# A change to a kernel

A Trainium2 kernel in raw Bass. Each change is traced through the code before it is run; then its result is given, and at the end why.

## The inputs

From the reference program:

~~~python
D_MODEL = 1024
BATCH = 1
SEQ = 1024
DEPTH = 1
DEC_BATCH = 1
DEC_SEQ = 512
PAST_LEN = 128
D_MIX = D_MODEL
HEAD_DIM = 64
CONV_W = 3 * D_MIX // 8
FOURIER_W = D_MIX // 4
SGU_W = D_MIX - CONV_W - FOURIER_W
CONV_HEADS = CONV_W // HEAD_DIM
FOURIER_GROUPS = FOURIER_W // HEAD_DIM
SGU_HEADS = SGU_W // HEAD_DIM
CONV_K = 3
CHUNK = 128
IN_W = 3 * CONV_W + FOURIER_W + 2 * SGU_W
SPLITS = (CONV_W, 2 * CONV_W, 3 * CONV_W, 3 * CONV_W + FOURIER_W, 3 * CONV_W + FOURIER_W + SGU_W)
N_EXPERTS = 16
CAPACITY_FACTOR = 2
D_EXPERT = D_MODEL
N_MOD = 6
EPS = 1e-6
kernel_name = 'hybrid_parallel_conv_fourier_sgu_ec_moe_encoder'
_drawn_inputs = setup_inputs
def setup_inputs(seed: int = 0) -> dict:
    key = jax.random.key(seed)
    ks = jax.random.split(key, 24)
    nrm = jax.random.normal
    f32 = jnp.float32
    return {
        'x_prompt': nrm(ks[0], (BATCH, SEQ, D_MODEL), f32),
        'x_sample': nrm(ks[1], (DEC_BATCH, DEC_SEQ, D_MODEL), f32),
        'c_prompt': nrm(ks[2], (BATCH, D_MODEL), f32),
        'c_sample': nrm(ks[3], (DEC_BATCH, D_MODEL), f32),
        'w_ada': nrm(ks[4], (DEPTH, D_MODEL, N_MOD * D_MODEL), f32) * (0.5 * D_MODEL ** -0.5),
        'b_ada': nrm(ks[5], (DEPTH, N_MOD * D_MODEL), f32) * 0.02,
        'g_mix': 1.0 + 0.02 * nrm(ks[6], (DEPTH, D_MODEL), f32),
        'w_in': nrm(ks[7], (DEPTH, D_MODEL, IN_W), f32) * D_MODEL ** -0.5,
        'conv_w': nrm(ks[8], (DEPTH, CONV_K, CONV_W), f32) * CONV_K ** -0.5,
        'g_sgu': 1.0 + 0.02 * nrm(ks[9], (DEPTH, SGU_W), f32),
        'w_spatial': nrm(ks[10], (DEPTH, SGU_HEADS, CHUNK, CHUNK), f32) * CHUNK ** -0.5,
        'b_spatial': 1.0 + 0.02 * nrm(ks[11], (DEPTH, SGU_HEADS, CHUNK), f32),
        'g_grp': 1.0 + 0.02 * nrm(ks[12], (DEPTH, D_MIX), f32),
        'w_out': nrm(ks[13], (DEPTH, D_MIX, D_MODEL), f32) * D_MIX ** -0.5,
        'g_ffn': 1.0 + 0.02 * nrm(ks[14], (DEPTH, D_MODEL), f32),
        'w_router': nrm(ks[15], (DEPTH, D_MODEL, N_EXPERTS), f32) * D_MODEL ** -0.5,
        'w_gate': nrm(ks[16], (DEPTH, N_EXPERTS, D_MODEL, D_EXPERT), f32) * D_MODEL ** -0.5,
        'w_up': nrm(ks[17], (DEPTH, N_EXPERTS, D_MODEL, D_EXPERT), f32) * D_MODEL ** -0.5,
        'w_down': nrm(ks[18], (DEPTH, N_EXPERTS, D_EXPERT, D_MODEL), f32) * D_EXPERT ** -0.5,
        'g_final': 1.0 + 0.02 * nrm(ks[19], (D_MODEL,), f32),
    }
def setup_inputs(seed=0):
    import zlib
    import numpy as np
    out = dict(_drawn_inputs(seed))
    spreads = {}
    factors = {'g_mix': 5.952,
     'g_sgu': 8.0,
     'b_spatial': 8.0,
     'g_grp': 8.0,
     'g_ffn': 8.0,
     'g_final': 2.829}
    for name, (base, spread) in spreads.items():
        noise = np.random.default_rng([zlib.crc32(name.encode()), seed]).standard_normal(out[name].shape)
        drawn = base * np.exp(spread * noise) if base else spread * noise
        out[name] = __import__('jax').numpy.asarray(drawn.astype(out[name].dtype))
    for name, factor in factors.items():
        out[name] = (out[name] * factor).astype(out[name].dtype)
    return out
~~~

## The kernel

This version passes the check below. Parts that the changes do not touch are left out, as marked.

~~~python
import numpy as np
import concourse.bass as bass
from concourse import mybir
P = 128
D = 1024
KB = D // P
W = (1024, 512)
BASE = (0, W[0])
TOK = sum(W)
NT = TOK // P
GT = 4
GW = GT * P
# ... lines 13 to 21 left out
NE = 16
CAP_P, CAP_S = 2 * W[0] // NE, 2 * W[1] // NE
CAP = CAP_P + CAP_S
CAPS = (CAP_P, CAP_S)
# ... lines 26 to 28 left out
CW = 256
N_CH = 12
RAW = 4
SPL = 6
# ... lines 33 to 43 left out
BLOCKS = (range(0, 3), range(3, 5), range(5, 8))
SPLIT_ORDER = [b for k in NORMS for b in BLOCKS[k]]
ROUTER = {2: (("tokens", 5), ("blocks", 6)), 3: (("logits", 6),), 4: (("tokens", 6), ("blocks", 7)), 5: (("logits", 7),),
# ... lines 47 to 51 left out
def z_steps(s):
    order = ["zf0", "zf1", "zv0", "ab0", "zv1", "vt0", "zv2", "vt1", "zu0", "vt2", "zu1", "zu2", "zc0", "sv0", "za0", "zb0",
             "zc1", "za1", "ssq2", "zb1", "zc2", "za2", "zb2"]
    out, blocks, ada = [], 0, 0
    for name in order:
        step = (name[:-1], int(name[-1]))
        out.append(step)
        if step[0] in COL:
            blocks += 1
            for _ in range(2 if s == 0 and blocks >= len(FIRST) else 0):
# ... lines 62 to 81 left out
def bank_events():
# ... lines 83 to 116 left out
    for s in range(2):
        for n, (kind, i) in enumerate(z_steps(s)):
# ... lines 119 to 141 left out
            for what, t in ROUTER.get(n, ()) if s else ():
                if what == "tokens":
                    job("lt", 0, t)
                if what == "blocks":
# ... lines 146 to 172 left out
                    job("ssq", s, 0)
            if t == 0:
                job("ssq", s, 1)
            if t >= 2 and (s, t) != (1, TL[1] - 1):
                job("lg", s, t - 2)
        if s == 0:
            x_blocks(1, 0, 0, 4)
            for kind, i in FIRST:
                opened(kind, 1, i, 0)
            x_blocks(1, 0, 4, KB)
            for kind, i in FIRST:
                filled(kind, 1, i, 0)
    job("lt", 1, 1)
    job("lg", 1, 2)
    job("lt", 1, 2)
    router_blocks(1, 3)
    job("lg", 1, 3)
# ... lines 190 to 196 stand in the diff
def drainer_of(key):
    name = key[0]
    if name in ("adam", "mod", "ada"):
        return "dve_mod"
    if name == "ssq":
        return "dve_sums"
    if name == "h2T" and key[1] and key[2] in (TL[1] - 3, TL[1] - 2):
        return "act"
    if name in ("hT", "h2T"):
        return "act" if key[3] % 2 == 0 else "dve"
    if name == "ab":
        return "dve" if key[3] else "act"
    if name == "out":
        return "act" if key[3] == NORMS[0] and key[1:3] != (1, TL[1] - 1) else "dve"
    return "act" if name in ("zc", "zf", "zu", "zv", "vt", "lg", "even") else "dve"
ADA_HALF = {("adam", 0): 0, ("mod", 0): 1, ("adam", 1): 0, ("mod", 1): 1, ("ada", 0): 0, ("ada", 1): 1, ("ada", 2): 0,
            ("ada", 3): 1}
def bank_plan(events):
    home, before, user, now_open, left = {}, {}, {}, set(), {b: -1 for b in range(8)}
    last_ada = max(n for n, (what, key) in enumerate(events) if key in ADA_HALF)
    for n, (what, key) in enumerate(events):
# ... lines 218 to 220 left out
        elif key[0] == "xe":
# ... lines 222 to 234 left out
def dft_constants():
# ... lines 236 to 240 left out
        both = np.stack([np.cos(ang), -np.sin(ang)], 3) / np.sqrt(s * HD)
# ... lines 242 to 247 left out
    return {"dft_0": seq(W[0]), "dft_1": seq(W[1]), "dft_head": head.astype(np.float32),
            "ident": np.eye(P, dtype=np.float32)}
def encoder_kernel(nc, a, y_p, y_s):
    K = 1024
# ... lines 252 to 300 left out
    raw = at("raw", 0, [RAW, KB * CW])
    xe = at("xe", 32 * K, [2, D])
    xT = at("xT", 40 * K, [KB, 2 * CAP], F32R)
    hid = at("hid", 52 * K, [FB, 2 * CAP], F32R)
    whi = at("whi", 64 * K, [SPL, KB * CW], F32R)
    wlo = at("wlo", 112 * K, [SPL, KB * CW], F32R)
    gu_l = at("gu_l", 160 * K, [2, 2, CAP])
    gu = at("gu", 163 * K, [2, 2, CAP])
    sg = at("sg", 166 * K, [2, CAP])
    hidf = at("hidf", 167.5 * K, [2, CAP])
# ... lines 311 to 325 left out
    ident = small("ident_sb", [P])
# ... lines 327 to 357 left out
    ps = nc.alloc_psum_tensor("ps", [P, 8, GW], F32)
# ... lines 359 to 369 left out
    home, before = bank_plan(events)
# ... lines 371 to 383 left out
    def bank(*key):
        return ps[:, home[key], :]
    def ada_bank(*key):
        return bank(*key)[:, AW * ADA_HALF[key]:AW * (ADA_HALF[key] + 1)]
# ... lines 388 to 431 left out
    xe_in, scattered = sems("xe_in", "scattered")
# ... lines 433 to 443 left out
    w_hi, w_split = sems("w_hi", "w_split")
    t_filled, t_hi, t_lo = sems("t_filled", "t_hi", "t_lo")
    gu_filled, lo_copied, gu_summed = sems("gu_filled", "lo_copied", "gu_summed")
    silu_done, hid_done, hid_hi, hid_lo = sems("silu_done", "hid_done", "hid_hi", "hid_lo")
    d_used, ysl_copied, ye_sum, ye_ready, ye_free = sems("d_used", "ysl_copied", "ye_sum", "ye_ready", "ye_free")
    gate_cur, idx_cur, first_rows, prompt_in, prompt_hi, prompt_lo = sems(
        "gate_cur", "idx_cur", "first_rows", "prompt_in", "prompt_hi", "prompt_lo")
    ssf_ready, var_f, std_f, rsf_ready, fin_ready = sems("ssf_ready", "var_f", "std_f", "rsf_ready", "fin_ready")
    accg_in, rows_sum, ssr_ready, var_r, std_r, rows_ready, rows_out, root_set = sems(
        "accg_in", "rows_sum", "ssr_ready", "var_r", "std_r", "rows_ready", "rows_out", "root_set")
    x_of = (a["x_prompt"][0], a["x_sample"][0])
    seq_of = [0] * TL[0] + [1] * TL[1]
    def x_rows(tt):
        s = seq_of[tt]
        return x_of[s][P * (tt - T0[s]):P * (tt - T0[s] + 1), :]
    def out_rows(tt):
        s = seq_of[tt]
        return (y_p, y_s)[s][0, P * (tt - T0[s]):P * (tt - T0[s] + 1), :]
    w_in, w_ada, w_out = a["w_in"][0], a["w_ada"][0], a["w_out"][0]
    w_g = a["w_gate"][0].rearrange("e (k p) f -> e p k f", p=P)
    w_u = a["w_up"][0].rearrange("e (k p) f -> e p k f", p=P)
# ... lines 465 to 470 stand in the diff
            src = (w_g, w_u)[j % 2][e, :, :, CW * (j // 2):CW * (j // 2 + 1)]
            dst = slot.rearrange("p (k f) -> p k f", k=KB)
        else:
            src = w_d[e, :, 2 * (j - 8):2 * (j - 8) + 2, :]
            dst = slot.rearrange("p (k f) -> p k f", k=2)
        eng.dma_start(dst, src).then_inc(raw_in[j % RAW], 16)
    with nc.Block() as block:
        @block.sync
        def _(sp):
            for name, at_row, n in (("c_prompt", V_C, 8), ("c_sample", V_C + 8, 8), ("g_mix", V_GMIX, 8),
                                    ("g_grp", V_GGRP, 8), ("g_sgu", V_GSGU, 3)):
                sp.dma_start(rows[at_row:at_row + n, :], a[name].rearrange("a (b n) -> (a b) n", n=P)
                             ).then_inc(rows_in, 16)
            sp.dma_start(rows[V_CONV:V_CONV + 9, :], a["conv_w"].rearrange("a k (b n) -> (a k b) n", n=P)
                         ).then_inc(rows_in, 16)
            def load_stream(n):
                c = stream[n]
# ... lines 488 to 571 left out
            with sp.Fori(0, NE - 1) as e:
                for j in range(N_CH):
                    sp.wait_ge(w_split, e * N_CH + (j + 1))
# ... lines 575 to 579 left out
            for j in range(N_CH - RAW):
                sp.wait_ge(w_split, (NE - 1) * N_CH + j + 1)
# ... lines 582 to 585 left out
            sp.wait_ge(t_filled, NE * 4)
            for tt in range(NT):
                if 2 <= tt < 10 and tt % 2 == 0:
                    sp.wait_ge(w_split, (NE - 1) * N_CH + 8 + tt // 2)
# ... lines 590 to 598 left out
        def _(pool):
# ... lines 600 to 622 left out
            def gather(e, copies):
# ... lines 624 to 627 left out
                pool.indirect_dma_start(xe[:, 0, :], None, h2_d, bass.IndirectOffsetOnAxis(ap=icur[:, 0:1], axis=0)
                                        ).then_inc(xe_in, 16)
                pool.indirect_dma_start(xe[:, 1, 0:D // 2], None, h2_half,
# ... lines 631 to 635 left out
                pool.wait_ge(ye_ready, e * 3 + 3)
                pool.sem_inc(pool_tick, 1)
                pool.indirect_dma_start(acc_d, bass.IndirectOffsetOnAxis(ap=iscat[:, 0:1], axis=0), ye[:, 0, :],
                                        None, compute_op=ALU.add).then_inc(scattered, 16)
                pool.indirect_dma_start(acc_d, bass.IndirectOffsetOnAxis(ap=iscat[0:CAP_S, 1:2], axis=0),
                                        ye[0:CAP_S, 1, :], None, compute_op=ALU.add).then_inc(scattered, 16)
                pool.wait_ge(scattered, e * 32 + 32)
                pool.nop().then_inc(ye_free, 1)
            pool.wait_ge(routed, 3)
            wait_filled(pool, "out", 1, TL[1] - 1, 1, 1)
            for i in range(GT):
                pool.wait_ge(h2_out[i], 16 * TL[0] // GT)
            pool.tensor_copy(icur[:, 0:1], rowg[:, 0, 0:1]).then_inc(idx_cur, 1)
            pool.wait_ge(idx_cur, 1)
            pool.indirect_dma_start(xe[:, 0, :], None, h2_d[0:W[0], :],
                                    bass.IndirectOffsetOnAxis(ap=icur[:, 0:1], axis=0)).then_inc(xe_in, 16)
            for i in range(2):
                pool.wait_ge(x2_out[i], 16 * NT // 2)
# ... lines 654 to 659 stand in the diff
            pool.wait_ge(routed, 7)
            with pool.Fori(0, NE - 1) as e:
                pool.wait_ge(t_filled, e * 4 + 4)
                gather(e + 1, e * 2 + 2)
                scatter(e, e * 2 + 3)
            pool.tensor_copy(iscat[:, :], rowid[:, :, NE - 1:NE].rearrange("p a b -> p (a b)")).then_inc(idx_cur, 1)
            pool.wait_ge(gu_filled, NE * FB)
            pool.wait_ge(idx_cur, NE * 2)
            pool.indirect_dma_start(accg[:, 0, :], None, acc_d, bass.IndirectOffsetOnAxis(ap=iscat[:, 0:1], axis=0)
                                    ).then_inc(accg_in, 16)
            pool.indirect_dma_start(accg[0:CAP_S, 1, :], None, acc_d,
                                    bass.IndirectOffsetOnAxis(ap=iscat[0:CAP_S, 1:2], axis=0)).then_inc(accg_in, 16)
            pool.wait_ge(fin_out, 16 * NT)
            pool.wait_ge(rows_ready, 1)
            pool.indirect_dma_start(y_p[0], bass.IndirectOffsetOnAxis(ap=iscat[:, 0:1], axis=0), ye[:, 0, :], None
                                    ).then_inc(rows_out, 16)
            pool.wait_ge(rows_ready, 2)
            pool.indirect_dma_start(y_s[0], bass.IndirectOffsetOnAxis(ap=rowy[0:CAP_S, 0:1], axis=0),
                                    ye[0:CAP_S, 1, :], None).then_inc(rows_out, 16)
        @block.scalar
        def _(act):
# ... lines 681 to 689 left out
            def split_hi(c):
# ... lines 691 to 704 left out
                act.activation(dst, wraw[:, n % RS, :], ACT.Copy).then_inc(ws_hi, 1)
# ... lines 706 to 713 left out
            act.dma_start(ident[:, :], a["ident"]).then_inc(small_in, 16)
# ... lines 715 to 720 left out
            act.activation(silw[:, :, 0:2], silc[:, :].rearrange("p (s k) -> p k s", s=2), ACT.Copy
# ... lines 722 to 732 left out
            def hT_drains(s, g, pairs):
                act.wait_ge(gsm_ready, 2 if pairs.stop <= 2 else 4)
                cols = slice(GW * g, GW * (g + 1))
                for i in pairs:
# ... lines 737 to 741 left out
                    step(act.activation(tmp, bank("hT", s, g, 2 * i), ACT.Identity, bias=shift_of(s, 2 * i),
                                        scale=scale_of(s, 2 * i)))
                    after_step()
                    drain(act.activation(hT[s][:, 0, 2 * i, cols], tmp, ACT.Copy), "hT", s, g, 2 * i)
                    act.wait_ge(ht_mod, n + 1)
                    act.activation(hT[s][:, 0, 2 * i + 1, cols], ht_d[s][n % 2][:, :], ACT.Copy).then_inc(hT_hi, 1)
            def router_step(n):
                for what, t in ROUTER.get(n, ()):
                    if what == "blocks":
# ... lines 751 to 755 left out
            def squares(s, k, blocks):
                for b in blocks:
# ... lines 758 to 765 left out
            def mixers(s):
# ... lines 767 to 770 left out
                for g in range(NG[s]):
                    cols = slice(GW * g, GW * (g + 1))
                    for kind, i in FIRST:
                        wait_filled(act, kind, s, i, g)
                        drain(act.activation(zfT[s][:, i, cols], bank(kind, s, i, g), ACT.Copy), kind, s, i, g)
                for n, (kind, i) in enumerate(z_steps(s)):
# ... lines 777 to 785 left out
                    for g in range(NG[s]):
                        cols = slice(GW * g, GW * (g + 1))
                        if kind == "zc":
# ... lines 789 to 791 left out
                            drain(act.activation(zca[s][:, cols], bank("zc", s, i, g), ACT.Copy), "zc", s, i, g)
                        if kind == "zu":
# ... lines 794 to 797 left out
                            drain(act.activation(Y[s][:, 5 + i, cols], bank("zu", s, i, g), ACT.Gelu_apprx_tanh),
                                  "zu", s, i, g)
                        if kind == "zv":
# ... lines 801 to 804 left out
                            drain(act.activation(vF[s][:, m % 2, :], bank("zv", s, i, g), ACT.Gelu_apprx_tanh),
                                  "zv", s, i, g)
                        if kind == "vt":
# ... lines 808 to 810 left out
                            drain(act.activation(v[s][:, GT * g:GT * (g + 1), P * i:P * (i + 1)],
                                                 bank("vt", s, i, g).rearrange("p (a n) -> p a n", a=GT), ACT.Copy),
                                  "vt", s, i, g)
                    if kind == "ab":
                        if s:
                            act.wait_ge(h2_ready, T0[1])
                        for c in range(TL[s] // 2):
                            wait_filled(act, "ab", s, c, 0)
                            drain(act.activation(AB[s][:, c, 1, :, :, :].rearrange("p a b c -> p (a b c)"),
                                                 bank("ab", s, c, 0), ACT.Copy), "ab", s, c, 0)
# ... lines 821 to 833 left out
            def y_split_hi(s, blocks):
                for b in blocks:
                    act.activation(Yhl[s][:, :, b, 0, :], Y[s][:, b, :].rearrange("p (g n) -> p g n", n=GW), ACT.Copy,
                                   scale=VT[:, V_GGRP + b:V_GGRP + b + 1]).then_inc(y_hi, 1)
            def mixers_end(s):
# ... lines 839 to 850 left out
                for fb in range(2):
                    wait_filled(act, "even", s, fb)
                    drain(act.activation(Y[s][:, 3 + fb, half:2 * half].rearrange("p (k q) -> p q k", q=2),
                                         bank("even", s, fb)[:, 0:half].rearrange("p (q k) -> p q k", q=2), ACT.Copy),
# ... lines 855 to 863 left out
            def h2T_drain(s, t):
                for half in range(2):
# ... lines 866 to 869 left out
                    drain(act.activation(h2T[:, GT * half:GT * (half + 1), :].rearrange("p b n -> p (b n)"),
                                         bank("h2T", s, t, half), ACT.Copy), "h2T", s, t, half)
# ... lines 872 to 886 left out
            def lg_drain(s, t):
                wait_filled(act, "lg", s, t)
                wait_lgt_free(act, s, t)
                drain(act.activation(lgT[:, :], bank("lg", s, t)[:, 0:P], ACT.Copy), "lg", s, t)
            def residual(s):
                act.wait_ge(ones_set, 2)
                for t in range(TL[s]):
# ... lines 894 to 896 left out
                    for h in range(2) if tt < NT - 1 else ():
# ... lines 898 to 903 left out
                        drain(act.activation(x2[:, tt % 2, GW * h:GW * (h + 1)], bank("out", s, t, NORMS[0], h), ACT.Copy,
# ... lines 905 to 939 left out
                for g in range(NG[0]):
                    hT_drains(0, g, range(2 * half, 2 * half + 2))
                if not half:
                    split_next()
            mixers(0)
            mixers_end(0)
            residual(0)
            mixers(1)
            mixers_end(1)
            residual(1)
            softmax_exp(1)
            def split(e, j, free=None):
                act.wait_ge(raw_in[j % RAW], e * (16 * N_CH // RAW) + 16 * (j // RAW + 1))
                if free:
                    act.wait_ge(*free)
                act.activation(whi[:, j % SPL, :], raw[:, j % RAW, :], ACT.Copy).then_inc(w_hi, 1)
            def first_tokens_hi():
# ... lines 957 to 965 stand in the diff
                    act.activation(xT[:, k:k + 5:4, 0:CAP],
                                   ps[:, k, 0:2 * CAP].rearrange("p (a n) -> p a n", a=2), ACT.Copy).then_inc(t_hi, 1)
            def hidden_hi(e, f):
                act.wait_ge(hid_done, e * FB + (f + 1))
                act.activation(hid[:, f, 0:CAP], hidf[:, f % 2, :], ACT.Copy).then_inc(hid_hi, 1)
            def final_square(t):
                act.wait_ge(fin_in[t], 16)
                if t:
                    act.wait_ge(ssf_ready, t)
                else:
                    act.wait_ge(ye_sum, NE)
                act.activation(ysl[:, :], fin[t][:, :], ACT.Square, accum_out=ssf[:, t:t + 1]).then_inc(ssf_ready, 1)
            def final_rsqrt(n):
                first, end = FIN_GROUPS[n]
                act.wait_ge(var_f, n + 1)
                act.activation(rsf[:, first:end], rsf[:, first:end], ACT.Sqrt).then_inc(std_f, 1)
            def expert(e, last=False):
                for f in range(FB):
                    b = 2 * (f % 2)
                    act.wait_ge(gu_filled, e * FB + (f + 1))
                    act.activation(gu_l[:, f % 2, :, :], ps[:, b:b + 2, CAP:2 * CAP], ACT.Copy).then_inc(lo_copied, 1)
                    if f:
                        hidden_hi(e, f - 1)
                    split(e, f + 4)
# ... lines 990 to 1003 left out
                if not last:
                    for i in range(2):
                        split(e + 1, i)
                    tokens_hi(e + 1)
                    for i in range(2):
                        split(e + 1, 2 + i, (d_used, e * 4 + (i + 1)))
                act.wait_ge(d_used, e * 4 + 4)
                act.activation(ysl[0:CAP_S, :].rearrange("p (a n) -> p a n", a=2), ps[CAP_S:2 * CAP_S, 6:8, :],
                               ACT.Copy).then_inc(ysl_copied, 1)
# ... lines 1013 to 1016 left out
            for i in range(2):
                split(0, i)
            first_tokens_hi()
            for i in range(2, 4):
                split(0, i)
# ... lines 1022 to 1031 left out
        def _(pe):
            order = [0]
            def open_bank(*key):
                assert events[order[0]] == ("open", key), (key, events[order[0]])
                order[0] += 1
                if before[key]:
                    wait_drained(pe, *before[key])
                return bank(*key)
# ... lines 1040 to 1045 left out
            def ada_mix(half):
                open_bank("adam", half)
# ... lines 1048 to 1053 left out
            def mod_columns(half):
                open_bank("mod", half)
                wait_drained(pe, "adam", half)
                for m in range(2):
                    tr = pe.transpose(ada_bank("mod", half)[:, P * m:P * (m + 1)], stage_m[:, half, P * m:P * (m + 1)],
                                      ident[:, :])
                fill(tr, "mod", half)
            def ada(c):
                n, k = c // KB, c % KB
                if k == 0:
                    open_bank("ada", n)
# ... lines 1065 to 1075 left out
            def x_blocks(s, g, first, end):
                pe.wait_ge(xn_ready, T0[s] + GT * (g + 1))
                for b in range(first, end):
                    out = open_bank("hT", s, g, b)
                    for t in range(GT):
                        tr = pe.transpose(out[:, P * t:P * (t + 1)], xg[s][:, g, t, P * b:P * (b + 1)], ident[:, :])
# ... lines 1082 to 1086 left out
            def z_first(s, g, i):
                if i == 0:
                    for kind, b in FIRST:
                        open_bank(kind, s, b, g)
                wait_pair(s, g, i)
                for k in (2 * i, 2 * i + 1):
                    for kind, b in FIRST:
# ... lines 1094 to 1096 left out
                        for w, h in ((0, 0), (0, 1), (1, 0)):
                            ins = mm(bank(kind, s, b, g), slot_of(c)[:, w, P * k:P * (k + 1)],
# ... lines 1099 to 1101 left out
            def w_in_block(s, kind, i):
                c = ("wi", s, kind, i)
                out = [open_bank(kind, s, i, g) for g in range(NG[s])]
# ... lines 1105 to 1114 left out
            def mixers(s):
                for i in range(KB // 2):
                    wait_pair(s, NG[s] - 1, i)
                for n, (kind, i) in enumerate(z_steps(s)):
# ... lines 1119 to 1123 left out
                    elif kind == "vt":
                        for g in range(NG[s]):
                            wait_drained(pe, "zv", s, i, g)
                            out = open_bank("vt", s, i, g)
                            for t in range(GT):
                                tr = pe.transpose(out[:, P * t:P * (t + 1)],
                                                  vF[s][:, (NG[s] * i + g) % 2, P * t:P * (t + 1)], ident[:, :])
                            fill(tr, "vt", s, i, g)
                    elif kind == "ab":
                        for g in range(NG[s]):
                            wait_drained(pe, "zf", s, 1, g)
                        for c in range(TL[s] // 2):
                            par, u = divmod(c, TL[s] // 4)
                            for half in range(2):
                                first = par + 2 * P * u + half * (W[s] // 2)
                                out = open_bank("ab", s, c, half)
# ... lines 1140 to 1148 left out
                    for what, t in ROUTER.get(n, ()) if s else ():
                        if what == "tokens":
                            router_tokens(0, t)
                        if what == "blocks":
# ... lines 1153 to 1157 left out
            def square_sums(s, k):
                pe.wait_ge(sq_added, 5 * s + {2: 2, 0: 4, 1: 5}[k])
                pe.wait_ge(ones_set, 1)
                out = open_bank("ssq", s, k)
# ... lines 1162 to 1164 left out
            def gating(s):
                pe.wait_ge(v_ready, T0[s] + TL[s])
                wait_drained(pe, "wsp", 1)
                for i in range(3):
                    for g in range(NG[s]):
                        out = open_bank("sv", s, i, g)
# ... lines 1171 to 1177 left out
            def sequence_dft(s):
                half, quarter, chunks = W[s] // 2, W[s] // 4, TL[s] // 4
                for par, name in enumerate(("even", "odd")):
                    out = [open_bank(name, s, fb) for fb in range(2)]
# ... lines 1182 to 1196 left out
            def w_out_tile(s, t):
                tile = slice(P * (t % GT), P * (t % GT + 1))
                for k in NORMS:
# ... lines 1200 to 1202 left out
                    blocks = BLOCKS[k]
                    out = [open_bank("out", s, t, k, h) for h in range(2)]
                    if t == 0:
                        pe.wait_ge(y_lo, KB * s + (6, 8, 3)[k])
                        if s == 0:
                            pe.wait_ge(ws_lo, max(split_n["wo", b] for b in blocks) + 1)
                    for b in blocks:
                        for y, w in ((0, 0), (0, 1), (1, 0)):
                            for h in range(2):
                                last = b == blocks[-1] and y == 1
                                ins = mm(out[h], Yhl[s][:, t // GT, b, y, tile], wo[:, b, w, GW * h:GW * (h + 1)],
                                         b == blocks[0] and y == w == 0, last)
# ... lines 1215 to 1218 left out
            def router_blocks(s, t):
                for half in range(2):
# ... lines 1221 to 1224 left out
                    out = open_bank("h2T", s, t, half)
                    for b in range(GT):
                        col = P * (GT * half + b)
                        tr = pe.transpose(out[:, P * b:P * (b + 1)], h2[:, t % GT, col:col + P], ident[:, :])
                    fill(tr, "h2T", s, t, half)
            def router_logits(s, t):
                out = open_bank("lg", s, t)
# ... lines 1232 to 1238 left out
            def router_tokens(s, t):
                out = open_bank("lt", s, t)
# ... lines 1241 to 1243 left out
            def affinity_rows(s):
                pe.wait_ge(aff_ready, s + 1)
                for g in range(NG[s]):
                    out = open_bank("aff", s, g)
                    for t in range(GT):
                        tr = pe.transpose(out[0:NE, P * t:P * (t + 1)], affm[s][:, GT * g + t, :], ident[:, :])
                    fill(tr, "aff", s, g)
            def index_columns(s):
                pe.wait_ge(topk_ready, s + 1)
                out = open_bank("idx", s)
                cap = CAPS[s]
                pe.transpose(out[0:cap, 0:NE], vals[0:NE, 0:cap], ident[0:NE, 0:NE])
                fill(pe.transpose(out[:, NE:2 * NE], idxf[0:NE, 0:P], ident[0:NE, 0:NE]), "idx", s)
            pe.wait_ge(rows_in, 16 * 6)
            pe.wait_ge(small_in, 16 * 2)
            out = open_bank("vec")
            fill(pe.transpose(out[:, 0:V_N], rows[0:V_N, :], ident[0:V_N, 0:V_N]), "vec")
            pe.wait_ge(wsp_in, 16)
            for n, heads in enumerate((range(4), range(4, N_SGU))):
                out = open_bank("wsp", n)
                for i, h in enumerate(heads):
                    tr = pe.transpose(out[:, P * i:P * (i + 1)], wsp6[:, h, :], ident[:, :])
# ... lines 1266 to 1304 left out
                        z_first(1, 0, i)
                        if i < 2:
                            x_blocks(1, 0, 2 * i + 4, 2 * i + 6)
            router_tokens(1, 1)
            router_logits(1, 2)
            router_tokens(1, 2)
            router_blocks(1, 3)
            router_logits(1, 3)
            router_tokens(1, 3)
            affinity_rows(1)
            def first_tokens():
                for k in range(4):
                    open_bank("xe", k)
                    pe.wait_ge(xe_in, 16)
                    for i in range(2):
                        cols = slice(P * (k + 4 * i), P * (k + 4 * i + 1))
                        tr = pe.transpose(ps[:, k, CAP * i:CAP * i + CAP_P], xe[:, 0, cols], ident[:, :])
                    tr.then_inc(prompt_in, 1)
# ... lines 1323 to 1331 stand in the diff
                for k in range(4):
                    for i in range(2):
                        cols = slice(P * (k + 4 * i), P * (k + 4 * i + 1))
                        pe.transpose(ps[:, k, CAP * i:CAP * i + CAP_P], xe[:, 0, cols], ident[:, :])
                    both = ps[:, k, 0:2 * CAP].rearrange("p (a n) -> p a n", a=2)[:, :, CAP_P:CAP]
                    pe.transpose(both, xe[:, 1, P * k:P * (k + 1)], ident[:, :]).then_inc(t_filled, 1)
            def product(out, slot, f):
                for k in range(KB):
                    w = slice(CW * k + P * (f % 2), CW * k + P * (f % 2) + P)
                    if k:
                        pe.matmul(out[:, 0:CAP], wlo[:, slot, w], xT[:, k, 0:CAP], start=False, stop=False,
                                  skip_group_check=True)
                    mm = pe.matmul(out[:, 0:2 * CAP], whi[:, slot, w], xT[:, k, :], start=k == 0, stop=k == KB - 1,
                                   skip_group_check=True)
                    if not k:
                        pe.matmul(out[:, 0:CAP], wlo[:, slot, w], xT[:, k, 0:CAP], start=False, stop=False,
                                  skip_group_check=True)
                return mm
            def down(e, k):
                for f in (2 * k, 2 * k + 1):
                    part = slice(0, CAP_P), slice(2 * CAP - CAP_P, 2 * CAP)
                    start, stop = f == 0, f == FB - 1
                    for n in range(2):
                        w = slice(D * (f % 2) + GW * n, D * (f % 2) + GW * (n + 1))
                        pe.matmul(ps[:, 4 + n, :], hid[:, f, part[0]], whi[:, (8 + k) % SPL, w], start=start, stop=False)
                        pe.matmul(ps[:, 4 + n, :], hid[:, f, part[0]], wlo[:, (8 + k) % SPL, w], start=False, stop=False)
                    for n in range(2):
                        w = slice(D * (f % 2) + GW * n, D * (f % 2) + GW * (n + 1))
                        pe.matmul(ps[:, 4 + n, :], hid[:, f, part[1]], whi[:, (8 + k) % SPL, w], start=False, stop=stop)
                    both = hid[:, f, CAP_P:CAP_P + 2 * CAP_S]
                    for n in range(2):
                        w = slice(D * (f % 2) + GW * n, D * (f % 2) + GW * (n + 1))
                        pe.matmul(ps[:, 6 + n, :], both, whi[:, (8 + k) % SPL, w], start=start, stop=False)
                        mm = pe.matmul(ps[:, 6 + n, :], both, wlo[:, (8 + k) % SPL, w], start=False, stop=stop)
                mm.then_inc(d_used, 1)
            def expert(e, last=False):
                for f in range(FB):
                    c, b = f // 2, 2 * (f % 2)
                    if f == 0:
                        pe.wait_ge(t_lo, e * 4 + 4)
                    if f >= 2:
                        pe.wait_ge(gu_summed, e * FB + (f - 1))
                    if f % 2 == 0:
                        pe.wait_ge(w_split, e * N_CH + (2 * c + 1))
                    product(ps[:, b, :], 2 * c % SPL, f)
                    if f % 2 == 0:
                        pe.wait_ge(w_split, e * N_CH + (2 * c + 2))
                    product(ps[:, b + 1, :], (2 * c + 1) % SPL, f).then_inc(gu_filled, 1)
                for k in range(4):
                    pe.wait_ge(w_split, e * N_CH + (9 + k))
# ... lines 1382 to 1394 left out
        def _(dve):
# ... lines 1396 to 1403 left out
            def split_lo(c):
                dve.wait_ge(ws_hi, split_n[c] + 1)
                pair_of = wo[:, c[1], :, :] if c[0] == "wo" else slot_of(c)
                dve.tensor_tensor(pair_of[:, 1, :], wraw[:, raw_n[c] % RS, :], pair_of[:, 0, :].bitcast(F32),
                                  ALU.subtract).then_inc(ws_lo, 1)
# ... lines 1409 to 1417 left out
            step(dve.tensor_tensor(sel[:, :], ident[:, 0:NE], ident[:, 32:32 + NE], ALU.add))
            for j in (2, 3):
                after_step()
                ins = dve.tensor_tensor(sel[:, :], sel[:, :], ident[:, 32 * j:32 * j + NE], ALU.add)
                step(ins) if j < 3 else ins.then_inc(sel_ready, 1)
            wait_filled(dve, "vec")
            drain(dve.tensor_copy(VT[:, :], bank("vec")[:, 0:V_N]), "vec")
# ... lines 1425 to 1441 left out
            def hT_drains(s, g, pairs):
                cols = slice(GW * g, GW * (g + 1))
                for i in pairs:
# ... lines 1445 to 1447 left out
                    dve.tensor_scalar(tmp, bank("hT", s, g, b), scale_of(s, b), shift_of(s, b),
                                      ALU.mult, ALU.add).then_inc(ht_mod, 1)
                    wait_drained(dve, "hT", s, g, b - 1)
                    dve.tensor_tensor(hT[s][:, 1, b - 1, cols], ht_a[s][n % 2][:, :],
                                      hT[s][:, 0, b - 1, cols].bitcast(F32), ALU.subtract).then_inc(hT_lo, 1)
                    dve.wait_ge(hT_hi, n + 1)
                    drain(dve.tensor_tensor(hT[s][:, 1, b, cols], tmp, hT[s][:, 0, b, cols].bitcast(F32),
                                            ALU.subtract), "hT", s, g, b)
# ... lines 1456 to 1483 left out
            def ab_drains(s):
                for c in range(TL[s] // 2):
# ... lines 1486 to 1488 left out
                    step(dve.tensor_tensor(both[0], both[1], bank("ab", s, c, 1), ALU.add))
                    after_step()
                    drain(dve.tensor_tensor(both[1], both[1], bank("ab", s, c, 1), ALU.subtract), "ab", s, c, 1)
# ... lines 1492 to 1497 left out
            def rs_var(s, k):
                tiles = slice(T0[s], T0[s] + TL[s])
                wait_filled(dve, "ssq", s, k)
                drain(dve.tensor_scalar(rsy[:, tiles, k], bank("ssq", s, k)[:, 0:TL[s]],
# ... lines 1502 to 1508 left out
            def mixers(s, between):
# ... lines 1510 to 1513 left out
                for n, (kind, i) in enumerate(z_steps(s)):
# ... lines 1515 to 1524 left out
                    for g in range(NG[s]):
                        cols = slice(GW * g, GW * (g + 1))
                        if kind == "za":
                            wait_filled(dve, "za", s, i, g)
                            wait_drained(dve, "zc", s, i, g)
                            drain(dve.tensor_tensor(zca[s][:, cols], bank("za", s, i, g), zca[s][:, cols], ALU.mult),
                                  "za", s, i, g)
                        if kind == "zb":
                            wait_filled(dve, "zb", s, i, g)
                            drain(dve.tensor_tensor(Y[s][:, i, cols], bank("zb", s, i, g), cv[s][:, cols], ALU.mult),
# ... lines 1535 to 1553 left out
            def gating(s):
                dve.wait_ge(bsp_in, 16 * N_SGU)
                for i in range(3):
                    for g in range(NG[s]):
# ... lines 1558 to 1561 left out
                        step(dve.scalar_tensor_tensor(
                            out=svt[:, :].rearrange("p (a n) -> p a n", a=GT),
                            in0=bank("sv", s, i, g).rearrange("p (a n) -> p a n", a=GT),
# ... lines 1565 to 1571 left out
            def y_split_lo(s, blocks):
                for b in blocks:
                    n_y[0] += 1
                    dve.wait_ge(y_hi, n_y[0])
                    dve.scalar_tensor_tensor(out=Yhl[s][:, :, b, 1, :],
                                             in0=Y[s][:, b, :].rearrange("p (g n) -> p g n", n=GW),
                                             scalar=VT[:, V_GGRP + b:V_GGRP + b + 1],
                                             in1=Yhl[s][:, :, b, 0, :].bitcast(F32), op0=ALU.mult, op1=ALU.subtract
                                             ).then_inc(y_lo, 1)
            def mixers_end(s):
# ... lines 1582 to 1589 left out
                for fb in range(2):
                    wait_filled(dve, "odd", s, fb)
                    wait_drained(dve, "even", s, fb)
                    o = bank("odd", s, fb)[:, 0:half].rearrange("p (q k) -> p q k", q=2)
# ... lines 1594 to 1596 left out
                    drain(dve.tensor_tensor(e, e, o, ALU.subtract), "odd", s, fb)
# ... lines 1598 to 1603 left out
            def h2T_drain(s, t):
# ... lines 1605 to 1608 left out
                drain(dve.tensor_copy(h2T[:, GT:KB, :].rearrange("p b n -> p (b n)"), bank("h2T", s, t, 1)),
                      "h2T", s, t, 1)
            def lt_drain(s, t):
                wait_filled(dve, "lt", s, t)
                drain(dve.tensor_copy(L[s][:, t, :], bank("lt", s, t)[:, 0:NE]), "lt", s, t)
            def last_tile():
# ... lines 1615 to 1620 left out
                for k in NORMS:
                    to = x if k == NORMS[0] else h
                    for n, cols in enumerate(half):
                        wait_filled(dve, "out", s, t, k, n)
                        drain(dve.scalar_tensor_tensor(out=to[:, cols], in0=bank("out", s, t, k, n),
# ... lines 1626 to 1650 left out
            def residual(s):
                dve.wait_ge(gtm_in, 16 * (s + 1))
                for t in range(TL[s]):
# ... lines 1654 to 1663 left out
                    for k, before in zip(NORMS[1:], NORMS):
# ... lines 1665 to 1667 left out
                        for h in range(2):
# ... lines 1669 to 1671 left out
                            drain(dve.scalar_tensor_tensor(out=o, in0=bank("out", s, t, k, h),
# ... lines 1673 to 1703 left out
            def softmax(s):
# ... lines 1705 to 1708 left out
                dve.tensor_tensor(L2[s][:, :, :], L[s][:, 0:n, :], smax[:, 0:n, :].to_broadcast([P, n, NE]), ALU.subtract
# ... lines 1710 to 1717 left out
            def aff_drains(s):
# ... lines 1719 to 1722 left out
                for g in range(NG[s]):
                    wait_filled(dve, "aff", s, g)
                    for q in range(2):
                        first, end = max(GW * g, half * q), min(GW * (g + 1), half * (q + 1))
                        if first < end:
                            ins = dve.tensor_copy(aff[HALF_AT * q:HALF_AT * q + NE, first - half * q:end - half * q],
                                                  bank("aff", s, g)[0:NE, first - GW * g:end - GW * g])
# ... lines 1730 to 1740 left out
            def topk_end(s):
# ... lines 1742 to 1750 left out
                step(dve.tensor_tensor(i0, i0, where, ALU.subtract))
# ... lines 1752 to 1761 left out
            def chosen(s):
# ... lines 1763 to 1770 left out
                if s:
                    dve.tensor_scalar(icur[:, 1:2], bank("idx", 1)[:, NE:NE + 1], 2.0, halfrow[:, 0:1], ALU.mult, ALU.add
                                      ).then_inc(first_rows, 1)
                dve.tensor_copy(gates[0:cap, s, :], bank("idx", s)[0:cap, 0:NE]).then_inc(routed, 1)
                dve.tensor_scalar(rowid[0:cap, s, :], bank("idx", s)[0:cap, NE:2 * NE], float(BASE[s]), None, ALU.add
                                  ).then_inc(routed, 1)
                if s:
                    dve.tensor_scalar(rowg[:, 1, :], bank("idx", 1)[:, NE:2 * NE], 2.0, halfrow[:, 0:1], ALU.mult, ALU.add
                                      ).then_inc(routed, 1)
                else:
                    dve.tensor_copy(rowg[:, 0, :], bank("idx", 0)[:, NE:2 * NE]).then_inc(routed, 1)
                if s:
                    dve.tensor_copy(rowy[0:cap, :], bank("idx", 1)[0:cap, 2 * NE - 1:2 * NE]).then_inc(routed, 1)
# ... lines 1784 to 1802 left out
            for n, (h0, h1) in enumerate(((0, 4), (4, N_SGU))):
                wait_filled(dve, "wsp", n)
                drain(dve.tensor_copy(wspT[:, h0:h1, :].rearrange("p a n -> p (a n)"),
                                      bank("wsp", n)[:, 0:P * (h1 - h0)]), "wsp", n)
# ... lines 1807 to 1816 left out
            def routing_of_prompt(n):
                for what, t in ROUTER.get(n, ()):
                    if what == "tokens":
                        lt_drain(0, t)
                    if what == "blocks":
                        h2T_drain(0, t)
                if n == SOFTMAX_STEP:
                    for j in range(2, GT):
                        dve.wait_ge(h2_out[j], 16 * TL[0] // GT)
                    softmax(0)
                if n == AFF_STEP:
                    aff_drains(0)
                for _ in range(ROUNDS.get(n, 0)):
                    topk_eight(0, n_round[0])
                    n_round[0] += 1
            def first_tokens_lo(k):
                dve.wait_ge(prompt_hi, k + 1)
                dve.tensor_tensor(xT[:, k:k + 5:4, CAP:CAP + CAP_P], first_of(k, 0, CAP_P),
                                  xT[:, k:k + 5:4, 0:CAP_P].bitcast(F32), ALU.subtract).then_inc(prompt_lo, 1)
            n_round = [0]
            mixers(1, routing_of_prompt)
            assert n_round[0] == CAP_P // 8
            mixers_end(1)
            residual(1)
            softmax(1)
# ... lines 1842 to 1849 stand in the diff
                dve.wait_ge(w_hi, e * N_CH + (j + 1))
                dve.tensor_tensor(wlo[:, j % SPL, :], raw[:, j % RAW, :], whi[:, j % SPL, :].bitcast(F32), ALU.subtract
                                  ).then_inc(w_split, 1)
            def tokens_lo(e):
                for k in range(4):
                    dve.wait_ge(t_hi, e * 4 + (k + 1))
                    dve.tensor_tensor(xT[:, k:k + 5:4, CAP:2 * CAP],
                                      ps[:, k, 0:2 * CAP].rearrange("p (a n) -> p a n", a=2),
                                      xT[:, k:k + 5:4, 0:CAP].bitcast(F32), ALU.subtract).then_inc(t_lo, 1)
            def hidden_lo(e, f):
                dve.wait_ge(hid_hi, e * FB + (f + 1))
                for dst, src in ((CAP, slice(CAP_P, CAP)), (CAP + CAP_S, slice(0, CAP_P))):
                    n = src.stop - src.start
                    dve.tensor_tensor(hid[:, f, dst:dst + n], hidf[:, f % 2, src], hid[:, f, src].bitcast(F32), ALU.subtract
                                      ).then_inc(hid_lo, 1)
            def outputs(e):
                dve.tensor_copy(gcur[:, :], gates[:, :, bass.ds(e, 1)].rearrange("p a b -> p (a b)")
                                ).then_inc(gate_cur, 1)
# ... lines 1868 to 1881 left out
            def expert(e, last=False):
                for f in range(FB):
                    b = 2 * (f % 2)
                    dve.wait_ge(lo_copied, e * FB + (f + 1))
                    dve.tensor_tensor(gu[:, f % 2, :, :], ps[:, b:b + 2, 0:CAP], gu_l[:, f % 2, :, :], ALU.add).then_inc(gu_summed, 1)
                    if f:
                        hidden_lo(e, f - 1)
                    split(e, f + 4)
# ... lines 1890 to 1892 left out
                if not last:
                    for i in range(2):
                        split(e + 1, i)
                    tokens_lo(e + 1)
                    for i in range(2):
                        split(e + 1, 2 + i)
# ... lines 1899 to 1920 left out
            def last_outputs():
# ... lines 1922 to 1929 left out
                dve.wait_ge(ye_free, NE)
                dve.wait_ge(d_used, e * 4 + 4)
                for n in range(2):
                    cols = slice(GW * n, GW * (n + 1))
                    dve.scalar_tensor_tensor(out=ye[:, 0, cols], in0=ps[:, 4 + n, :], scalar=gcur[:, 0:1],
                                             in1=gtf_b[:, 0, cols], op0=ALU.mult, op1=ALU.mult).then_inc(ye_ready, 1)
                dve.wait_ge(ye_ready, e * 3 + 2)
                dve.wait_ge(accg_in, 32)
                dve.tensor_tensor(ye[:, 0, :], ye[:, 0, :], accg[:, 0, :], ALU.add).then_inc(rows_sum, 1)
                dve.wait_ge(ysl_copied, NE)
                y = ye[0:CAP_S, 1, :]
                dve.tensor_tensor(y.rearrange("p (a n) -> p a n", a=2), ps[0:CAP_S, 6:8, :],
                                  ysl[0:CAP_S, :].rearrange("p (a n) -> p a n", a=2), ALU.add).then_inc(ye_sum, 1)
                dve.wait_ge(ye_sum, NE + 1)
                dve.scalar_tensor_tensor(out=y, in0=y, scalar=gcur[0:CAP_S, 1:2], in1=gtf_b[0:CAP_S, 1, :],
                                         op0=ALU.mult, op1=ALU.mult).then_inc(ye_ready, 1)
                dve.wait_ge(ye_ready, e * 3 + 3)
                dve.tensor_tensor(y, y, accg[0:CAP_S, 1, :], ALU.add).then_inc(rows_sum, 1)
# ... lines 1948 to 1959 stand in the diff
            with dve.Fori(0, NE - 1) as e:
                expert(e)
            expert(NE - 1, last=True)
            last_outputs()
_INS = ["x_prompt", "x_sample", "c_prompt", "c_sample", "w_ada", "b_ada", "g_mix", "w_in", "conv_w", "g_sgu",
        "w_spatial", "b_spatial", "g_grp", "w_out", "g_ffn", "w_router", "w_gate", "w_up", "w_down", "g_final"]
_OUTS = [(1, w, D) for w in W]
def kernel(**inputs):
    import concourse.bacc as bacc
    from concourse.bass_utils import run_bass_kernel_spmd
    nc = bacc.Bacc("TRN2", target_bir_lowering=False, num_devices=1)
    sent, aps = {}, {}
    arrays = {name: np.ascontiguousarray(inputs[name]) for name in _INS} | dft_constants()
    for name, x in arrays.items():
        sent[f"in_{name}"] = x
        aps[name] = nc.dram_tensor(f"in_{name}", x.shape, mybir.dt.from_np(x.dtype), kind="ExternalInput").ap()
    outs = [nc.dram_tensor(f"out_{i}", s, F32, kind="ExternalOutput").ap() for i, s in enumerate(_OUTS)]
    encoder_kernel(nc, aps, *outs)
    r = run_bass_kernel_spmd(nc, [sent], core_ids=[0])
    return tuple(r.results[0][f"out_{i}"] for i in range(2))
~~~

## The check

Each version is built for the chip and then run in the instruction-level simulator with its race detector on. The run must end, and the outputs must be finite and agree with the reference within bounds. A version can fail by a data race, a semaphore race, a deadlock, NaN or inf, wrong values, a read of memory that it has not written, or a refusal by the build. The simulator fills memory that was never written with NaN and refuses most reads of bytes that still belong to an earlier tile.

## Change 1, to the kernel above

~~~diff
--- before.py
+++ after.py
@@ -190,7 +190,7 @@
     job("lt", 1, 3)
     for g in range(NG[1]):
         job("aff", 1, g)
-    for k in range(GT):
+    for k in range(GT + 1):
         opened("xe", k)
     job("idx", 1)
     return events
@@ -465,6 +465,8 @@
     w_d = a["w_down"][0].rearrange("e (k p) f -> e p k f", p=P)
     def first_of(k, first, end):
         return ps[:, k, 0:2 * CAP].rearrange("p (a n) -> p a n", a=2)[:, :, first:end]
+    def sample_of(blocks):
+        return bank("xe", GT).rearrange("p (k n) -> p k n", k=KB)[:, blocks.start:blocks.stop:blocks.step, :]
     def load_chunk(eng, e, j):
         slot = raw[:, j % RAW, :]
         if j < 8:
@@ -654,6 +656,8 @@
             for i in range(GT):
                 pool.wait_ge(h2_out[i], 16 * NT // GT)
             pool.nop().then_inc(ye_free, 1)
+            pool.wait_ge(w_hi, 1)
+            pool.tensor_tensor(wlo[:, 0, :], raw[:, 0, :], whi[:, 0, :].bitcast(F32), ALU.subtract).then_inc(w_split, 1)
             pool.wait_ge(first_rows, 1)
             pool.indirect_dma_start(xe[:, 1, 0:D // 2], None, h2_half,
                                     bass.IndirectOffsetOnAxis(ap=icur[:, 1:2], axis=0)).then_inc(xe_in, 16)
@@ -957,9 +961,8 @@
                 for k in range(4):
                     act.wait_ge(prompt_in, k + 1)
                     act.activation(xT[:, k:k + 5:4, 0:CAP_P], first_of(k, 0, CAP_P), ACT.Copy).then_inc(prompt_hi, 1)
-                for k in range(4):
-                    act.wait_ge(t_filled, k + 1)
-                    act.activation(xT[:, k:k + 5:4, CAP_P:CAP], first_of(k, CAP_P, CAP), ACT.Copy).then_inc(t_hi, 1)
+                act.wait_ge(t_filled, 4)
+                act.activation(xT[:, :, CAP_P:CAP], sample_of(range(KB)), ACT.Copy).then_inc(t_hi, 4)
             def tokens_hi(e):
                 for k in range(4):
                     act.wait_ge(t_filled, e * 4 + (k + 1))
@@ -1323,9 +1326,10 @@
             def sample_tokens():
                 pe.wait_ge(xe_in, 32)
                 for k in range(4):
-                    pe.transpose(first_of(k, CAP_P, CAP), xe[:, 1, P * k:P * (k + 1)], ident[:, :]).then_inc(t_filled, 1)
+                    pe.transpose(sample_of(range(k, k + 5, 4)), xe[:, 1, P * k:P * (k + 1)], ident[:, :]).then_inc(t_filled, 1)
                 pe.wait_ge(prompt_lo, 4)
             first_tokens()
+            open_bank("xe", GT)
             index_columns(1)
             def tokens(e):
                 pe.wait_ge(xe_in, e * 32 + 32)
@@ -1842,8 +1846,6 @@
             aff_drains(1)
             for n in range(CAP_S // 8):
                 topk_eight(1, n)
-                if n < 4:
-                    first_tokens_lo(n)
             topk_end(1)
             chosen(1)
             def split(e, j):
@@ -1948,12 +1950,13 @@
                 for n in range(2):
                     rows_final(n)
             dve.memset(tick[:, 0:1], 0.0).then_inc(ye_sum, 1)
-            for i in range(2):
-                split(0, i)
+            dve.wait_ge(w_split, 1)
+            split(0, 1)
             for k in range(4):
-                dve.wait_ge(t_hi, k + 1)
-                dve.tensor_tensor(xT[:, k:k + 5:4, CAP + CAP_P:2 * CAP], first_of(k, CAP_P, CAP),
-                                  xT[:, k:k + 5:4, CAP_P:CAP].bitcast(F32), ALU.subtract).then_inc(t_lo, 1)
+                first_tokens_lo(k)
+            dve.wait_ge(t_hi, 4)
+            dve.tensor_tensor(xT[:, :, CAP + CAP_P:2 * CAP], sample_of(range(KB)), xT[:, :, CAP_P:CAP].bitcast(F32),
+                              ALU.subtract).then_inc(t_lo, 4)
             for i in range(2, 4):
                 split(0, i)
             dve.wait_ge(gtf_in, 32)
~~~

### Trace

1. The hunks, in order.
- `bank_events`: a fifth event `opened("xe", 4)` before `job("idx", 1)`.
- New `sample_of(blocks)`: `bank("xe", GT)` viewed as [128, 8, 64] fp32.
- GpSimd gains `wait_ge(w_hi, 1)` and the subtract for chunk 0 into `wlo[:, 0, :]`, `w_split` +1.
- ScalarE: four sample copies become one, wait `t_filled` 4, `t_hi` +4.
- TensorE: sample transposes go to `sample_of`; `open_bank("xe", GT)` follows `first_tokens()`.
- VectorE: `first_tokens_lo` leaves the top-k loop.
- VectorE: `split(0, 0)` becomes `wait_ge(w_split, 1)`; then `split(0, 1)`, four `first_tokens_lo`, one sample subtract with `t_lo` +4.

2. Shapes. `CAP_P` = 128, `CAP_S` = 64, `CAP` = 192. A bank has `GW` = 512 columns, 8 blocks of 64. For k = 0, `range(0, 5, 4)` gives slice 0:5:4, blocks 0 and 4; k = 1 gives 1 and 5; k = 3 gives 3:8:4, blocks 3 and 7. The old path sent `first_of(k, ...)` halves to `xT[:, k:k + 5:4, ...]`, also blocks k and k+4. Block j of the bank therefore lands in `xT[:, j, 128:192]` as before. The four transposes write all 512 columns, 128 each, inside one bank, so the whole-bank reads meet only written bytes.

3. Four transposes into one bank. The Trainium skill, "PSUM — Partial Sum Buffer", states that `first_mm` clears the written bits but not the data, and that several transposes packed in one bank are fine because nothing accumulates. Blocks 0 and 4 keep their values while k = 1 to 3 follow.

4. Event order. TensorE asserts `events[order[0]] == ("open", key)`. It opens xe 0 to 3 in `first_tokens()`, then `("xe", 4)`, then `("idx", 1)` in `index_columns(1)`. The list has the same order, so the assertion holds.

5. Which bank is `home["xe", 4]`? The body of `elif key[0] == "xe":` is left out. `first_tokens` opens `("xe", k)` and writes `ps[:, k, ...]`, so the xe keys 0 to 3 sit at banks 0 to 3; the home of key 4 is not printed. The key is in `now_open` terms still open when `idx` is placed, and `open_bank` runs `wait_drained(pe, *before[key])` for the earlier user. TensorE writes the bank only later, in `sample_tokens`, behind that wait.

6. New bank, write against reads. All four `t_filled` increments sit on the transposes. ScalarE reads after `wait_ge(t_filled, 4)`. VectorE reads after `wait_ge(t_hi, 4)`, which the ScalarE copy raises from 0 to 4 on completion. No two engines are in the bank together.

7. New bank, reads against the next write. The first TensorE product waits `t_lo >= e * 4 + 4` = 4, raised only by the VectorE subtract that last reads the bank. The `down` writes to banks 4 to 7 and `tokens(1)` come after that wait in the TensorE stream, so any home is free by then.

8. Counts of `t_filled`, `t_hi`, `t_lo`. Each still totals 4 for expert 0's tokens. `tokens_hi(1)` waits 5 to 8, `tokens_lo(1)` waits 5 to 8, expert 15 waits `t_lo` 64. The removed waits were `t_filled` 1 to 3 and `t_hi` 1 to 3; no printed wait remains on a value that the jump from 0 to 4 skips.

9. Legality of the GpSimd subtract. `wlo`, `raw` and `whi` are SBUF tensors at 112K, 0 and 64K, and all start at partition 0; no PSUM operand appears. The output is `F32R`. The Trainium skill does not say whether GpSimd may write that dtype, so this point stays a build risk.

10. Its inputs. `split(0, 0)` on ScalarE waits `raw_in[0] >= 16` and writes `whi[:, 0, :]` with `w_hi` +1; `wait_ge(w_hi, 1)` covers both reads.

11. Its output. `wlo[:, 0, :]` spans bytes 112K to 120K per partition (2048 × 4 bytes). Could an earlier phase still use those bytes? GpSimd has passed `x2_out[i] >= 16 * NT // 2` and `h2_out[i] >= 16 * NT // GT`, so every tile of `x2` and `h2` is stored. `w_hi >= 1` puts it after `residual(1)` and `softmax_exp(1)` in the ScalarE stream. The old write sat behind `chosen(1)` on VectorE; the new one runs beside `aff_drains(1)`, top-k and `chosen(1)`. The addresses of `aff`, `affm`, `vals` and `idxf` are left out. The printed lines show no overlap.

12. Can `w_split >= 1` be met by two increments? VectorE's `split(0, 1)` also adds 1. `dve.wait_ge(w_split, 1)` stands before it, so value 1 comes from GpSimd alone, 2 from chunk 1, 3 and 4 from `split(0, 2)`, `split(0, 3)`. Sync's reload of `raw` slot 0 waits `w_split >= 1`, after the GpSimd read. TensorE's f = 0 waits 1, then 2. Expert 0 still totals 12.

13. Reuse of slot 0. Chunk 6 rewrites `whi[:, 0]` and `wlo[:, 0]` at f = 2. ScalarE's `split(0, 6)` needs `gu_filled >= 3`, which follows TensorE's wait on `w_split` 1, so the GpSimd accesses are finished.

14. GpSimd neighbours. Before it is a `nop`; after it the gather reads `icur[:, 1:2]` behind `first_rows` and writes `xe`. Neither touches `wlo`, `whi` or `raw`.

15. Moved `first_tokens_lo(k)`. It waits `prompt_hi >= k + 1`, after ScalarE has read bank k and written `xT[..., 0:128]`. The old sample writes into banks 0 to 3 are gone. The next write there follows `prompt_lo >= 4` and `t_lo >= 4`.

16. Is there a cycle? GpSimd waits `w_hi` 1; ScalarE reaches `split(0, 0)` after `softmax_exp(1)` and needs `raw_in[0]`. Neither needs the gather held behind that wait; the first loads of `raw` are left out. VectorE `chosen(1)` raises `first_rows`, GpSimd gathers, `xe_in` reaches 32, TensorE raises `t_filled` to 4. ScalarE runs split 0, split 1, `prompt_hi` 1 to 4, then the sample copy. VectorE's waits `w_split` 1, `w_hi` 2, `prompt_hi` 4, `t_hi` 4 are each met by an earlier link. `pe.wait_ge(prompt_lo, 4)` comes after the transposes, so the chain ends.

17. Weighing. The printed lines show no certain fault. Possible ones, in order met: a refusal of the `F32R` output on GpSimd or of a fifth xe bank, then an overlap of the earlier `wlo` write with routing buffers. The riskiest new access is the GpSimd write of `wlo[:, 0, :]`; `pool.wait_ge(w_hi, 1)` closes it in front and `dve.wait_ge(w_split, 1)` behind. The version is expected to pass.

Verdict before the run: it passes the check (chance of passing: 66 in 100).

### Result

The version passed the check. It also gave the right result on a Trainium2 chip.

## Why change 1 passed

A near version failed with a data race:

~~~text
PsumBankConflict: PSUM bank conflict (core 0): PE WRITE(ps) and the earlier DVE READ(ps) both use PSUM bank 0, partitions 0-31, and nothing orders them: the earlier instruction is DVE instruction #527 and engine PE is only synchronized with DVE instructions through #524.
Prior Instruction I-6701 : DVE TensorTensor wait:S[prompt_hi]>=1 out=[dt.float32r@xT_129_set+192:[[3072, 128], [1536, 2], [1, 128]]] in=[dt.float32@ps_set:[[4096, 128], [192, 2], [1, 128]], dt.float32@xT_129_set:[[3072, 128], [1536, 2], [1, 128]]] op=AluOpType.subtract  update:S[prompt_lo]++1
[cut]
~~~

From that version to this one:

~~~diff
--- before.py
+++ after.py
@@ -191,5 +191,5 @@
     for g in range(NG[1]):
         job("aff", 1, g)
-    for k in range(GT):
+    for k in range(GT + 1):
         opened("xe", k)
     job("idx", 1)
@@ -466,4 +466,6 @@
     def first_of(k, first, end):
         return ps[:, k, 0:2 * CAP].rearrange("p (a n) -> p a n", a=2)[:, :, first:end]
+    def sample_of(blocks):
+        return bank("xe", GT).rearrange("p (k n) -> p k n", k=KB)[:, blocks.start:blocks.stop:blocks.step, :]
     def load_chunk(eng, e, j):
         slot = raw[:, j % RAW, :]
@@ -960,7 +962,6 @@
                     act.wait_ge(prompt_in, k + 1)
                     act.activation(xT[:, k:k + 5:4, 0:CAP_P], first_of(k, 0, CAP_P), ACT.Copy).then_inc(prompt_hi, 1)
-                for k in range(4):
-                    act.wait_ge(t_filled, k + 1)
-                    act.activation(xT[:, k:k + 5:4, CAP_P:CAP], first_of(k, CAP_P, CAP), ACT.Copy).then_inc(t_hi, 1)
+                act.wait_ge(t_filled, 4)
+                act.activation(xT[:, :, CAP_P:CAP], sample_of(range(KB)), ACT.Copy).then_inc(t_hi, 4)
             def tokens_hi(e):
                 for k in range(4):
@@ -1326,7 +1327,8 @@
                 pe.wait_ge(xe_in, 32)
                 for k in range(4):
-                    pe.transpose(first_of(k, CAP_P, CAP), xe[:, 1, P * k:P * (k + 1)], ident[:, :]).then_inc(t_filled, 1)
+                    pe.transpose(sample_of(range(k, k + 5, 4)), xe[:, 1, P * k:P * (k + 1)], ident[:, :]).then_inc(t_filled, 1)
                 pe.wait_ge(prompt_lo, 4)
             first_tokens()
+            open_bank("xe", GT)
             index_columns(1)
             def tokens(e):
@@ -1953,8 +1955,7 @@
             for k in range(4):
                 first_tokens_lo(k)
-            for k in range(4):
-                dve.wait_ge(t_hi, k + 1)
-                dve.tensor_tensor(xT[:, k:k + 5:4, CAP + CAP_P:2 * CAP], first_of(k, CAP_P, CAP),
-                                  xT[:, k:k + 5:4, CAP_P:CAP].bitcast(F32), ALU.subtract).then_inc(t_lo, 1)
+            dve.wait_ge(t_hi, 4)
+            dve.tensor_tensor(xT[:, :, CAP + CAP_P:2 * CAP], sample_of(range(KB)), xT[:, :, CAP_P:CAP].bitcast(F32),
+                              ALU.subtract).then_inc(t_lo, 4)
             for i in range(2, 4):
                 split(0, i)
~~~

The change moves `first_tokens_lo(k)` out of the top-k loop to behind `chosen(1)`. In the original kernel those VectorE reads of PSUM banks 0 to 3 stood ahead of `chosen(1)`. Its `first_rows` increment releases the gather that brings `xe_in` to 32, and so the TensorE sample transposes. The move removes that order, and `pe.wait_ge(prompt_lo, 4)` stands only after the transposes.

The near version still wrote `first_of(k, CAP_P, CAP)`. Its message names the VectorE subtract that waits `prompt_hi>=1` and updates `prompt_lo`, which is `first_tokens_lo(0)`, reading columns 0 to 127 and 192 to 319 of bank 0. The TensorE instruction is cut; it is likely the sample transpose for k = 0, writing columns 128 to 191 and 320 to 383. The columns are disjoint. The Trainium skill, "PSUM — Partial Sum Buffer", states that two engines in one bank and quadrant collide whatever the addresses, and the message applies the same rule.

The passing version removes the sharing: `pe.transpose(sample_of(range(k, k + 5, 4)), ...)` writes the fifth bank, opened by `open_bank("xe", GT)`. That bank passes from TensorE to ScalarE by `act.wait_ge(t_filled, 4)`, to VectorE by `dve.wait_ge(t_hi, 4)`, and back by `pe.wait_ge(t_lo, e * 4 + 4)`. Banks 0 to 3 are next written after `prompt_lo` reaches 4.

The trace in hindsight. Step 15 decided it: "The old sample writes into banks 0 to 3 are gone", with steps 6 and 7 closing the new bank. Step 17 ranked the GpSimd write of `wlo[:, 0, :]` riskiest, while the near version failed at the moved `first_tokens_lo`. Step 5 (home of the fifth bank, `now_open`), step 7 (where `tokens(1)` is called), step 11 (routing buffer addresses), step 12 (Sync's reload of `raw`) and step 16 (first loads of `raw`) rested on left-out lines. The result settles that the fifth bank and the `F32R` output on GpSimd build, and the chip gave right values with them. The race detector reported no overlap on `wlo`.

To carry over. When a PSUM read is moved later in its engine's stream, list the semaphore chains that started behind its old place and check every TensorE write into the same bank, disjoint columns included. Each such write needs a wait that covers the read, directly or through a chain of signals, or a bank or quadrant of its own.
